# A change to a kernel

A Trainium2 kernel in raw Bass. Each change is traced through the code before it is run; then its result is given, and at the end why.

## The inputs

From the reference program:

~~~python
D_MODEL = 1024
BATCH = 1
SEQ = 256
DEPTH = 1
CHUNK = 64
N_HEADS = 8
HEAD_DIM = 64
ATTN_WIDTH = N_HEADS * HEAD_DIM
N_IDX_HEADS = 4
IDX_DIM = 64
TOPK_MAX = 256
Q_BLOCK = 128
POOL_WINDOWS = (2, 4, 8, 16)
N_POOL_GROUPS = 4
POOL_WIDTH = 512
POOL_GROUP = POOL_WIDTH // N_POOL_GROUPS
N_BRANCHES = 2
PEER_HEADS = 8
PEER_QDIM = 128
PEER_HALF = PEER_QDIM // 2
N_KEYS = 128
N_EXPERTS = N_KEYS * N_KEYS
PEER_TOPK = 16
TOKEN_BLOCK = 128
EPS = 1e-6
IN_SIZES = (ATTN_WIDTH, HEAD_DIM, HEAD_DIM, N_IDX_HEADS * IDX_DIM, IDX_DIM, N_IDX_HEADS, POOL_WIDTH, N_BRANCHES * D_MODEL)
IN_WIDTH = sum(IN_SIZES)
DEPTH_2 = 2
N_MIXERS = 2
N_A = (DEPTH_2 + 1) // N_MIXERS
N_B = DEPTH_2 // N_MIXERS
S5_WIDTH = D_MODEL
S5_GROUP = 16
S5_GROUPS = S5_WIDTH // S5_GROUP
S5_STATE = 64
S5_CHUNK = 128
S5_DT_MIN = 1e-3
S5_DT_MAX = 1e-1
HEAD_DIM_2 = D_MODEL // N_HEADS
ATTN_WIDTH_2 = N_HEADS * HEAD_DIM_2
MOBA_BLOCK = 256
MOBA_TOPK = 3
ROPE_THETA = 500000.0
ROT_DIM = HEAD_DIM_2 // 4
def setup_inputs(seed=0):
    out = dict(first_inputs(seed))
    for name, value in second_inputs(seed + 1).items():
        if name != "x":
            out[name + "_2"] = value
    return out
def setup_inputs(seed=0):
    import zlib
    import numpy as np
    out = dict(_drawn_inputs(seed))
    spreads = {}
    factors = {'g_norm1': 2.914,
     'g_q': 8.0,
     'g_k': 8.0,
     'g_ik': 4.483,
     'ffn_norm_2': 3.695,
     'mix_norm_2': 6.15,
     's5_a_re_2': 8.0,
     's5_b_re_2': 3.077,
     's5_b_im_2': 3.013,
     's5_c_re_2': 3.144,
     's5_c_im_2': 3.063,
     'moba_q_norm_2': 8.0,
     'moba_k_norm_2': 8.0}
    for name, (base, spread) in spreads.items():
        noise = np.random.default_rng([zlib.crc32(name.encode()), seed]).standard_normal(out[name].shape)
        drawn = base * np.exp(spread * noise) if base else spread * noise
        out[name] = __import__('jax').numpy.asarray(drawn.astype(out[name].dtype))
    for name, factor in factors.items():
        out[name] = (out[name] * factor).astype(out[name].dtype)
    return out
~~~

## The kernel

This version passes the check below. Parts that the changes do not touch are left out, as marked.

~~~python
from contextlib import ExitStack
import numpy as np
import concourse.bass as bass
from concourse import mybir
F32 = mybir.dt.float32
F32R = mybir.dt.float32r
U32 = mybir.dt.uint32
ALU = mybir.AluOpType
ACT = mybir.ActivationFunctionType
AX_X = mybir.AxisListType.X
P = 128
D = 1024
DC = D // P
T = 256
TT = T // P
# ... lines 16 to 23 left out
PH, PK, NKEYS = 8, 16, 128
NSLOT = PH * PK
UVB = 12
GRP = 4
# ... lines 28 to 33 stand in the diff
NPAIR = SG // 2
HALF = T // 2
MH, MD = 8, 128
ROT = MD // 8
NS = 4
SLOT = 3072
ADW = 768
# ... lines 41 to 45 left out
def unit_plan():
# ... lines 47 to 57 left out
    add("s5in", 4, 2 * DC * P)
    add("s5b", 8, 4 * 4 * P)
    add("glu", 4, 2 * DC * P)
# ... lines 61 to 67 left out
PLAN = unit_plan()
UNIT = {(name, i): u for u, (name, i, _) in enumerate(PLAN)}
# ... lines 70 to 91 left out
def build(nc, a, out):
    ctx = ExitStack()
    with ctx:
        def sb(name, shape, dt=F32):
            return ctx.enter_context(nc.sbuf_tensor(name, shape, dt))
        def sem(name):
            return ctx.enter_context(nc.semaphore(name))
        ring = sb("ring", [P, NS, SLOT])
        X = sb("X", [P, TT, D])
# ... lines 101 to 111 left out
        stat = sb("stat", [P, 16])
# ... lines 113 to 117 left out
        s5p = sb("s5p", [P, 16, NPAIR])
# ... lines 119 to 122 left out
        arena = sb("arena", [P, 28672])
# ... lines 124 to 133 left out
        def part(at, *shape):
            n = int(np.prod(shape))
            v = arena[:, at:at + n]
            if len(shape) == 2:
                v = v.rearrange("p (a b) -> p a b", b=shape[1])
            if len(shape) == 3:
                v = v.rearrange("p (a b c) -> p a b c", b=shape[1], c=shape[2])
            return v
        brow = part(0, 4, D)
# ... lines 143 to 162 left out
        tmp = part(26952, 2, 512)
# ... lines 164 to 191 left out
        Ec = part(0, NPAIR, HALF)
        Es = part(4096, NPAIR, HALF)
        et0 = part(8192, NPAIR // 2, HALF)
        et1 = part(10240, NPAIR // 2, HALF)
        cri = part(8192, 2, NPAIR, SN)
        crt = part(9216, 2, NPAIR, SN)
        cp_re = part(10240, NPAIR, SN)
        cp_im = part(10752, NPAIR, SN)
        CC = part(11264, 3, NPAIR, 2 * SN)
        gT = part(8192, DC, T)
        rrow = XN[:, 1, 0:T]
# ... lines 203 to 208 stand in the diff
        msq = part(6144, 8, MD)
        mrt = part(7168, 4, 8, ROT)
        gain_rope = part(7680, 2 * 4, TT * ROT)
        causal = part(7936, T)
# ... lines 213 to 230 left out
        bq = hpart(1280, 2, NSLOT).bitcast(U32)
        bqf = hpart(1536, 2, NSLOT)
        ei = hpart(1792, 2, NSLOT)
# ... lines 234 to 238 left out
        eidx = sb("eidx", [P, TT, NSLOT], U32)
# ... lines 240 to 243 left out
        dots = sb("dots", [P, 2 * GRP])
# ... lines 245 to 247 left out
        PB = [ctx.enter_context(nc.psum_tensor(f"PB{b}", [P, 512], F32)) for b in range(8)]
# ... lines 249 to 257 left out
        unit_done = sem("unit_done")
        half_done = sem("half_done")
        ident_ready = sem("ident_ready")
        dve_link, act_link, pool_link = sem("dve_link"), sem("act_link"), sem("pool_link")
# ... lines 262 to 280 left out
        x_done = sem("x_done")
# ... lines 282 to 285 left out
        dot_done, gelu_done, diag_done, uv_used = sem("dot_done"), sem("gelu_done"), sem("diag_done"), sem("uv_used")
        gu_done, silu_done, a_done = sem("gu_done"), sem("silu_done"), sem("a_done")
        pw_hi_done, pw_lo_done = sem("pw_hi_done"), sem("pw_lo_done")
        gu_hi_done, gu_lo_done, dn_hi_done, dn_lo_done = (sem("gu_hi_done"), sem("gu_lo_done"), sem("dn_hi_done"),
                                                          sem("dn_lo_done"))
# ... lines 291 to 298 stand in the diff
        mq_act, mq_dve = sem("mq_act"), sem("mq_dve")
        causal_ready, rope_ready = sem("causal_ready"), sem("rope_ready")
        mg_full, mg_ready = sem("mg_full"), sem("mg_ready")
        mlg_full, mL_done, mnm_ready, mexp_done, mp_ready = (sem("mlg_full"), sem("mL_done"), sem("mnm_ready"),
                                                             sem("mexp_done"), sem("mp_ready"))
# ... lines 304 to 309 stand in the diff
        def col(name):
            return cols[:, COLS[name][0]:COLS[name][1]]
        def w_chunk(u, c, k, kn=DC):
            o = (c * kn + k) * P
            return ring[:, u % NS, o:o + P]
        ffn_base = [UNIT[(f"ffn{f}", 0)] for f in range(4)]
# ... lines 316 to 331 left out
        def _(sp):
            def load(name, n, i0=0):
                for i in range(i0, i0 + n):
                    u = UNIT[(name, i)]
                    words = PLAN[u][2]
                    if u >= NS:
                        sp.wait_ge(unit_done, u - NS + 1)
                    sp.dma_start(ring[:, u % NS, 0:words], a[name][i]).then_inc(w_here[u % NS], 16)
            def load_ffn(f):
# ... lines 341 to 343 left out
                def one(j, row):
                    sp.dma_start(ring[:, (u0 + j) % NS, :], w[bass.ds(row, P), :]).then_inc(
                        w_here[(u0 + j) % NS], 16)
                if f == 0:
                    sp.wait_ge(unit_done, u0 - NS + 1)
                    one(0, 0)
                    sp.wait_ge(uv_used, TT * NSLOT)
                    first = 1
                rounds = (FU - first) // NS
                with sp.Fori(0, rounds) as i:
                    for j in range(first, first + NS):
                        sp.wait_ge(unit_done, i * NS + (u0 + j - NS + 1))
                        one(j, i * (NS * P) + (f * FU + j) * P)
                for j in range(first + rounds * NS, FU):
                    sp.wait_ge(unit_done, u0 + j - NS + 1)
# ... lines 359 to 389 left out
            load("s5in", 4)
            load("s5b", 8)
            load("glu", 4)
# ... lines 393 to 395 left out
            for i in range(12):
                u = UNIT[("qkv", i)]
                sp.wait_ge(unit_done, u - NS + 1)
# ... lines 399 to 401 left out
            for t in range(TT):
                sp.wait_ge(x_done, 4 * 7 + 2 * t + 2)
                sp.dma_start(out[t * P:(t + 1) * P, :], X[:, t, :]).then_inc(stored, 16)
            sp.wait_ge(stored, 32)
        @block.tensor
        def _(pe):
            def here(u):
                pe.wait_ge(w_here[u % NS], 16 * (u // NS + 1))
# ... lines 410 to 414 left out
            def transposes(n):
                pe.wait_ge(dg_ready, DG[n])
                for q in range(4):
                    if q == 3:
                        pe.wait_ge(hT_dve, 4 * n + 2)
                    for j in range(2):
                        for t in range(TT):
                            dc = 2 * q + j
                            mm = pe.matmul(tr_bank(n, q)[:, j * T + t * P:j * T + (t + 1) * P],
                                           lhsT=X[:, t, dc * P:(dc + 1) * P], rhs=dg[:, t, :], start=True, stop=True)
# ... lines 425 to 432 stand in the diff
                                              X[:, t, dc * P:(dc + 1) * P], ident[:, :])
                        if t:
                            mm.then_inc(tr_full, 1)
# ... lines 436 to 439 left out
                for t in range(TT):
                    mm = pe.matmul(PB[bank][:, t * P:(t + 1) * P], lhsT=ones[:, :], rhs=dg[:, t, :], start=True, stop=True)
                mm.then_inc(r_full, 1)
# ... lines 443 to 455 stand in the diff
            products = ((gu_hi, h_hi), (gu_hi, h_lo), (gu_lo, h_hi))
            def split_first(name, n, q):
                h_pair_ready(n, q)
                w_part = SPLIT[(name, 0)]
                pe.wait_ge(pw_lo_done, w_part + 1)
                for c in range(2):
# ... lines 462 to 467 left out
                    if q == 3:
                        mm.then_inc(half_done if c == 0 else unit_done, 1)
            def split_chunks(name, n, banks_free):
                for i in range(1, n):
                    w_part = SPLIT[(name, i)]
                    pe.wait_ge(pw_lo_done, w_part + 1)
                    for c in range(2):
                        banks_free(2 * i + c)
# ... lines 476 to 480 left out
                        mm.then_inc(half_done if c == 0 else unit_done, 1)
            def natural(name, src, ready=None, midway=None):
                for i in range(4):
                    if i == 2 and midway:
                        midway()
                    u = UNIT[(name, i)]
                    if ready is None:
                        here(u)
# ... lines 489 to 499 left out
                    mm.then_inc(unit_done, 1)
# ... lines 501 to 513 left out
            for i in (2, 3):
                pe.wait_ge(w_here[i], 16)
                for kk in range(4):
                    k = 4 * (i - 2) + kk
                    if kk == 3:
                        pe.wait_ge(unit_done, i)
# ... lines 520 to 522 left out
                mm.then_inc(unit_done, 1)
# ... lines 524 to 530 left out
            for i in range(2):
# ... lines 532 to 540 left out
                mm.then_inc(unit_done, 1)
            chunks("tz", 3, hT, free01(tz_done, 0))
            def gates(i0, i1):
                for i in range(i0, i1):
                    u = UNIT[("zg", i)]
                    here(u)
                    for c in range(2):
# ... lines 548 to 551 left out
                        mm.then_inc(half_done if c == 0 else unit_done, 1)
# ... lines 553 to 564 left out
            for t in range(TT):
                S = (t + 1) * P
# ... lines 567 to 594 left out
            def logits(t):
                S = (t + 1) * P
# ... lines 597 to 641 left out
            for i in range(4):
                u = UNIT[("up", i)]
                here(u)
                for c in range(2):
# ... lines 646 to 648 left out
                    for b, src in enumerate((yat, ypT)):
                        for k in range(4):
                            mm = pe.matmul(PB[c][:, b * T:(b + 1) * T], lhsT=w_chunk(u, c, 4 * b + k),
                                           rhs=src[:, k, :], start=(k == 0), stop=(k == 3))
                    mm.then_inc(half_done if c == 0 else unit_done, 1)
# ... lines 654 to 666 left out
            for i in range(4):
                u = UNIT[("pq", i)]
                here(u)
                for c in range(2):
# ... lines 671 to 673 left out
                    for k in range(DC):
                        mm = pe.matmul(PB[c][:, 0:T], lhsT=w_chunk(u, c, k), rhs=hT[:, k, :],
                                       start=(k == 0), stop=(k == DC - 1))
                    mm.then_inc(half_done if c == 0 else unit_done, 1)
# ... lines 678 to 680 left out
            pe.wait_ge(x_done, 4)
            for t in range(TT):
                for n in range(2):
                    clear(2 + 2 * t + n)
                for n in range(t * NSLOT, (t + 1) * NSLOT):
                    pe.wait_ge(diag_done, n + 1)
                    for h in range(2):
# ... lines 688 to 693 stand in the diff
                def gate_up(j, i=0):
                    pe.wait_ge(gu_lo_done, i * NS + (a0 + j + 1))
                    pe.wait_ge(a_done, i * NS + (a0 + j + 1))
                    for b in range(2):
# ... lines 698 to 704 left out
                def down(j, i=0, stop=False):
# ... lines 706 to 715 left out
                    mm.then_inc(unit_done, 1)
# ... lines 717 to 748 left out
            for q in range(4):
                split_first("s5in", N_S5, q)
            root_row(N_S5, 4)
            split_chunks("s5in", 4, lambda c: pe.wait_ge(u_done, c - 1) if c >= 2 else None)
            pe.wait_ge(u_done, 8)
            pe.wait_ge(x_done, 12)
            pe.wait_ge(tab_ready, 2)
            def s5_in(i):
                half, q = i // 8, i % 8
                u = UNIT[("s5b", i // 2)]
# ... lines 759 to 765 stand in the diff
                        mm = pe.matmul(bu_bank(i, b)[:, j * P:(j + 1) * P], lhsT=ring[:, u % NS, o:o + P],
                                       rhs=uT[:, q, half * HALF:(half + 1) * HALF], start=True, stop=True)
                    if b == 0 and q % 2 == 1:
                        continue
                if q % 2 == 0:
                    mm.then_inc(bu_full, 1)
                else:
                    mm.then_inc(unit_done, 1)
            def s5_out(i):
                q = i % 8
                pe.wait_ge(o_ready, i + 1)
                for j in range(4):
                    for m, (c, o) in enumerate(((0, 0), (1, 1), (2, 2), (2, 3))):
                        mm = pe.matmul(PB[6 + i % 2][32 * j:32 * j + 32, 0:HALF],
                                       lhsT=CC[:, c, 4 * q + j, :], rhs=s5w[:, 4 + 4 * (i % 2) + o, j, :],
                                       start=False, stop=(m == 3), skip_group_check=True)
                mm.then_inc(y_full, 1)
            def s5_skip(i):
                half, q = i // 8, i % 8
                if i >= 2:
                    pe.wait_ge(y_done, i - 1)
                pe.matmul(PB[6 + i % 2][:, 0:HALF], lhsT=dskip[:, q, :], rhs=uT[:, q, half * HALF:(half + 1) * HALF],
                          start=True, stop=False, skip_group_check=True)
            s5_in(0)
            s5_in(1)
            pe.wait_ge(dskip_ready, 8)
            for i in range(16):
# ... lines 793 to 801 stand in the diff
            ffn(2)
            def qkv_pair(m, q):
                w_part = SPLIT[("qkv", 2 * m + q // 2)]
# ... lines 805 to 811 left out
                if q % 2:
                    mm.then_inc(unit_done, 1)
# ... lines 814 to 834 left out
            def moba_logits(t, h, bank, o):
                S = (t + 1) * P
# ... lines 837 to 893 left out
        def _(dve):
            v = nc.vector
            count = Count()
            def tell(ins, s):
                ins.then_inc(s, 1)
                dve.wait_ge(s, count.up(s))
            def note(ins, s):
                ins.then_inc(s, 1)
                count.up(s)
            def link(ins):
                tell(ins, dve_link)
# ... lines 905 to 951 left out
            def split_next_block(f):
                dve.wait_ge(gu_hi_done, FU * f + 1)
                v.tensor_tensor(gu_lo[:, 0, :], ring[:, ffn_base[f] % NS, 0:2 * D], gu_hi[:, 0, :].bitcast(F32),
                                ALU.subtract).then_inc(gu_lo_done, 1)
            def trail(name, i):
                p = SPLIT[(name, i)]
                dve.wait_ge(pw_hi_done, p + 1)
                v.tensor_tensor(gu_lo[:, p % 2, :], ring[:, UNIT[(name, i)] % NS, 0:2 * D],
                                gu_hi[:, p % 2, :].bitcast(F32), ALU.subtract).then_inc(pw_lo_done, 1)
# ... lines 961 to 964 left out
            def ada_ring(i):
                dve.wait_ge(w_here[i], 16)
                for kk in range(4):
                    ins = v.scalar_tensor_tensor(out=acc(i // 2), in0=ring[:, i, kk * ADW:(kk + 1) * ADW],
# ... lines 969 to 971 left out
            def ada_halves(e0, e1):
                for e in range(e0, e1):
# ... lines 974 to 978 left out
                    for kk in range(2):
                        k = 4 * (i % 2) + 2 * (e % 2) + kk
                        ins = v.scalar_tensor_tensor(out=acc(i // 2), in0=ada_half(e)[:, kk * ADW:(kk + 1) * ADW],
# ... lines 982 to 999 left out
            dt_, mag, f1, f16, f128 = (s5p[:, i, :] for i in range(5))
# ... lines 1001 to 1030 left out
            dve.wait_ge(unit_done, 4)
# ... lines 1032 to 1064 left out
            dve.wait_ge(unit_done, UNIT[("nat", 1)] + 1)
            for t in range(TT):
                src = PB[4 + t]
# ... lines 1068 to 1082 left out
            for h0, h1, b in ((0, 8, 0), (8, 10, 1), (10, 12, 2)):
                zt = zq[:, :, h0:h1, :]
                gb = rows[:, b * HD:(b + 1) * HD].unsqueeze(1).unsqueeze(1).broadcast_to([P, TT, h1 - h0, HD])
                ins = v.tensor_tensor(zt, zt, gb, ALU.mult)
# ... lines 1087 to 1091 left out
            for t in range(TT):
                S = (t + 1) * P
# ... lines 1094 to 1117 left out
            def a2_row():
# ... lines 1119 to 1121 left out
                for m in range(2):
                    dve.wait_ge(g2_full, m + 1)
                    row = brow[:, 2, m * 512:(m + 1) * 512]
# ... lines 1125 to 1132 left out
            def softmax_out(base, t, Lt, S):
                dve.wait_ge(exp_done, base + t + 1)
                link(v.reciprocal(rmax[:, t, 3, :], rmax[:, t, 2, :]))
                tell(v.tensor_tensor(Lt[:, :, 0:S], Lt[:, :, 0:S],
                                     rmax[:, t, 3, :].unsqueeze(2).broadcast_to([P, NH, S]), ALU.mult), p_ready)
            for t in range(TT):
                S = (t + 1) * P
                Lv = (L, L1)[t].rearrange("p (jj hf r) s -> p jj hf r s", jj=2, hf=2)
                def masks(g, dst, S=S, t=t, Lv=Lv):
                    r, jj = g % 2, g // 2
                    src = PB[2 + g][:, :].rearrange("p (a s) -> p a s", a=2)[:, :, 0:S]
                    tell(v.tensor_tensor(Lv[:, jj, :, r, 0:S], src,
                                         maskb[:, t, 0:S].unsqueeze(1).broadcast_to([P, 2, S]), ALU.add), L_done)
# ... lines 1146 to 1160 left out
            for dc in range(DC):
# ... lines 1162 to 1164 left out
                else:
                    dve.wait_ge(unit_done, UNIT[("up", i)] + 1)
                link(v.tensor_tensor(tmp[:, 0, 0:T], PB[c][:, 0:T], sg[:, dc, :], ALU.mult))
                link(v.tensor_tensor(tmp[:, 1, 0:T], PB[c][:, T:2 * T], sg[:, DC + dc, :], ALU.mult))
                tell(v.tensor_tensor(mixT[:, dc, :], tmp[:, 0, 0:T], tmp[:, 1, 0:T], ALU.add), mixT_done)
                for i in ((), (0,), (1,), (2, 3))[dc // 2] if dc % 2 else ():
                    u = UNIT[("wo", i)]
# ... lines 1172 to 1182 stand in the diff
                        dve.wait_ge(t0_full, T0_ORDER.index(name) + 1)
                    else:
                        dve.wait_ge(unit_done, last + 1)
                    for n in range(2):
                        xs = X[:, t, n * 512:(n + 1) * 512]
                        note(v.scalar_tensor_tensor(out=xs, in0=PB[2 + 2 * t + n][:, :], scalar=scale if scale else stat[:, 12 + t:13 + t],
                                                    in1=xs, op0=ALU.mult, op1=ALU.add), x_done)
                dve.wait_ge(x_done, count.n[x_done.name])
            residual_plain(1.0, "wo", UNIT[("wo", 3)])
# ... lines 1192 to 1194 left out
            def h2_rows():
                dve.wait_ge(tr_full, 8)
                for t in range(TT):
                    link(v.scalar_tensor_tensor(out=XN[:, t, :], in0=X[:, t, :], scalar=stat[:, 6 + t:7 + t],
                                                in1=brow[:, 2, :], op0=ALU.mult, op1=ALU.mult))
                    tell(v.tensor_tensor(XN[:, t, :], XN[:, t, :], brow[:, 1, :], ALU.add), h2_ready)
            def top16(vals, idx, src):
                link(v.max(vals[:, 0:8], src))
                link(v.max_index(idx[:, 0:8], vals[:, 0:8], src))
                wk = work[:, 0:src.shape[1]]
                link(v.match_replace(out=wk, in_to_replace=vals[:, 0:8], in_values=src, imm_value=GONE))
                link(v.max(vals[:, 8:16], wk))
                link(v.max_index(idx[:, 8:16], vals[:, 8:16], wk))
            def route(k, step):
                t, h = divmod(k, PH)
                hs = slice(h * PK, (h + 1) * PK)
                if step < 2:
                    if step == 0:
                        dve.wait_ge(sc_done, h + 1)
                    half = 2 * h + step
                    top16(tv[:, half, :], ti[:, half, :], sco[:, t, half, :])
                    link(v.tensor_copy(tif[:, half, :], ti[:, half, :]))
# ... lines 1217 to 1223 left out
                else:
# ... lines 1225 to 1227 left out
                    for b in range(2):
                        link(v.tensor_tensor(oneh[:, :, :], bqf[:, b, hs].unsqueeze(2).broadcast_to([P, PK, PK]),
                                             iota16[:, :].unsqueeze(1).broadcast_to([P, PK, PK]), ALU.is_equal))
                        link(v.tensor_tensor(oneh[:, :, :], oneh[:, :, :],
                                             tif[:, 2 * h + b, :].unsqueeze(1).broadcast_to([P, PK, PK]), ALU.mult))
# ... lines 1233 to 1240 left out
            def gathered(g, meanwhile):
                o = GRP * (g % 2)
                t = g * GRP // NSLOT
                gt = gate[:, t, :, :].rearrange("p h k -> p (h k)")
                for i in range(GRP):
                    n = GRP * g + i
# ... lines 1247 to 1252 left out
                dve.wait_ge(gelu_done, g + 1)
                for i in range(GRP):
                    weigh(GRP * g + i, o + i, gt)
            def weigh(n, o, gt):
                slot = n % NSLOT
                v.tensor_scalar(diag(n), ident[:, :], gl[:, o:o + 1], gt[:, slot:slot + 1], ALU.mult,
                                ALU.mult).then_inc(diag_done, 1)
            def gathered_singly(g):
                t = g * GRP // NSLOT
                gt = gate[:, t, :, :].rearrange("p h k -> p (h k)")
                for i in range(GRP):
                    n, o = GRP * g + i, GRP * (g % 2) + i
                    u = uv[n % UVB]
# ... lines 1266 to 1290 stand in the diff
                    dve.wait_ge(gu_hi_done, i * NS + (a0 + j + 1))
                    v.tensor_tensor(gu_lo[:, j % 2, :], ring[:, (u0 + j) % NS, 0:2 * D], gu_hi[:, j % 2, :].bitcast(F32),
                                    ALU.subtract).then_inc(gu_lo_done, 1)
                def split_down(j, i=0):
                    dve.wait_ge(dn_hi_done, i * NS + (a0 + j + 1))
                    v.tensor_tensor(dn_lo[:, j % 2, :], ring[:, (u0 + j) % NS, 2 * D:3 * D],
                                    dn_hi[:, j % 2, :].bitcast(F32), ALU.subtract).then_inc(dn_lo_done, 1)
# ... lines 1298 to 1300 left out
                def activation(j, i=0):
# ... lines 1302 to 1306 left out
                    dve.wait_ge(unit_done, i * NS + (u0 + j - 1))
                    v.tensor_copy(a_hi[:, j % 2, :], act_a[:, :]).then_inc(a_hi_done, 1)
                    dve.wait_ge(a_hi_done, i * NS + (a0 + j + 1))
                    v.tensor_tensor(a_lo[:, j % 2, :], act_a[:, :], a_hi[:, j % 2, :].bitcast(F32),
                                    ALU.subtract).then_inc(a_done, 1)
# ... lines 1312 to 1322 left out
                link(v.tensor_scalar(stat[:, 12:14], stat[:, 6:8], 0.5, None, ALU.mult))
# ... lines 1324 to 1353 left out
            def s5_tables(j):
# ... lines 1355 to 1375 left out
                elif 15 <= j < 18:
                    cre, cim = (s5p[:, b, :].unsqueeze(2).broadcast_to([P, NPAIR, SN]) for b in (8, 9))
# ... lines 1378 to 1381 left out
                    elif j == 16:
                        link(v.tensor_tensor(cp_re, crt[:, 0, :, :], crt[:, 1, :, :], ALU.subtract))
# ... lines 1384 to 1387 left out
                elif 18 <= j < 20:
                    b = j - 18
                    pr, cs = slice(64 * b, 64 * b + 64), slice(SN * b, SN * (b + 1))
                    link(v.tensor_copy(CC[pr, 0, :, cs], cp_re[pr]))
                    link(v.tensor_scalar(CC[pr, 1, :, cs], cp_re[pr], -1.0, None, ALU.mult))
                    tell(v.tensor_scalar(CC[pr, 2, :, cs], cp_im[pr], -1.0, None, ALU.mult), tab_ready)
# ... lines 1394 to 1396 left out
            for c in range(DC):
                if c % 2 == 0 and 2 <= c <= 4:
                    trail("s5in", c // 2 + 1)
                if c % 2 == 0:
                    dve.wait_ge(half_done, HALVES[("s5in", c // 2)] + 1)
                else:
                    dve.wait_ge(unit_done, UNIT[("s5in", c // 2)] + 1)
                tell(v.tensor_tensor(uT[:, c, :], PB[c % 2][:, 0:T], rrow, ALU.mult), u_done)
            dve.wait_ge(tab_ready, 2)
            for i in range(16):
                half, q = i // 8, i % 8
                if q % 2 == 0:
                    dve.wait_ge(bu_full, half * 4 + q // 2 + 1)
                else:
                    dve.wait_ge(unit_done, UNIT[("s5b", i // 2)] + 1)
# ... lines 1412 to 1424 stand in the diff
                if i == 8:
                    dve.wait_ge(last_kept, 16)
                    wr, wi = s5p[:, 14, :], s5p[:, 15, :]
                    v.tensor_tensor(t0, wr, c128, ALU.mult)
                    link(v.tensor_tensor(t1, wi, s128, ALU.mult))
                    v.tensor_tensor(t2, wr, s128, ALU.mult)
# ... lines 1431 to 1445 stand in the diff
            split_next_block(1)
            residual_plain(1.0, "s5out", UNIT[("s5out", 3)])
            ffn(1)
            ffn(2)
            head(N_MOBA)
            def keep_second_tile(m):
                dve.wait_ge(unit_done, UNIT[("qkv", 2 * m + 1)] + 1)
                tell(v.tensor_scalar(qkv[:, 1, 4 * m:4 * m + 4, :],
                                     PB[3 + 2 * (m % 2)][:, :].rearrange("p (h d) -> p h d", h=4), stat[:, 7:8], None,
                                     ALU.mult), mq_dve)
            def turn_heads(m):
# ... lines 1457 to 1460 left out
                c1, s2, c2, s1 = (gain_rope[:, 4 * (m // 2) + k, :].rearrange("p (t r) -> p t r", t=TT).unsqueeze(2)
                                  .broadcast_to([P, TT, 4, ROT]) for k in range(4))
# ... lines 1463 to 1467 left out
                link(v.tensor_tensor(x1, r[0], r[1], ALU.subtract))
                ins = v.tensor_tensor(x2, r[2], r[3], ALU.add)
                if m == 3:
                    tell(ins, qk_ready)
                else:
                    link(ins)
# ... lines 1474 to 1487 left out
            for m in range(4):
# ... lines 1489 to 1499 left out
                if m == 1:
                    head_roots(0)
                    for part_ in (0, 1):
                        zk = qkv[:, :, 4 * part_:4 * part_ + 4, :]
                        rk = hstat[:, 2, 8 * part_:8 * part_ + 8].rearrange("p (t h) -> p t h", t=TT)
                        ins = v.tensor_tensor(zk, zk, rk.unsqueeze(3).broadcast_to([P, TT, 4, MD]), ALU.mult)
# ... lines 1506 to 1520 left out
            def moba_max(t):
                S = (t + 1) * P
# ... lines 1523 to 1531 left out
            def moba_share(t):
                S = (t + 1) * P
# ... lines 1534 to 1558 left out
        def _(act):
            s = nc.scalar
            count = Count()
            def tell(ins, sm):
                ins.then_inc(sm, 1)
                act.wait_ge(sm, count.up(sm))
            act.dma_start(cols[:, :], a["cols"]).then_inc(cols_here, 16)
            act.dma_start(X[:, :, :], a["x"].rearrange("(t p) d -> p t d", p=P)).then_inc(x_here, 16)
# ... lines 1567 to 1580 left out
            def norm(n):
                if n:
                    tell(s.activation(stat[:, 14:15], ones[:, 0:1], ACT.Sqrt), act_link)
                if n:
                    act.wait_ge(x_done, 4 * n - 2)
# ... lines 1586 to 1621 left out
            act.wait_ge(unit_done, UNIT[("nat", 1)] + 1)
            for t in range(TT):
                tell(s.copy(zq[:, t, 0:NH, :], PB[2 + t][:, :].rearrange("p (h d) -> p h d", h=NH)), natq_out)
            def wait_chunk(name, i, c):
                if c == 0:
                    act.wait_ge(half_done, HALVES[(name, i)] + 1)
                else:
                    act.wait_ge(unit_done, UNIT[(name, i)] + 1)
# ... lines 1630 to 1640 left out
            def relus(t):
                S = (t + 1) * P
# ... lines 1643 to 1645 left out
                for r in range(2):
                    src = PB[2 + 2 * t + r][:, :].rearrange("p (a s) -> p a s", a=2)[:, :, 0:S]
# ... lines 1648 to 1702 left out
            def gelus(g):
                o = GRP * (g % 2)
                act.wait_ge(dot_done, GRP * g + GRP)
                s.activation(gl[:, o:o + GRP], dots[:, o:o + GRP], ACT.Gelu).then_inc(gelu_done, 1)
# ... lines 1707 to 1713 stand in the diff
                        s.activation(gl[:, o:o + 1], dots[:, o:o + 1], ACT.Gelu).then_inc(gelu_done, 1)
                    continue
                gelus(g)
                if g % 4 == 2 and g // 4 + LEAD < NUNIT:
                    gate_exp(g // 4 + LEAD)
            def ffn(f):
# ... lines 1720 to 1725 left out
                def lead_down(j, i=0):
                    act.wait_ge(unit_done, i * NS + (u0 + j - 1))
# ... lines 1728 to 1731 left out
                if f == 0:
                    act.wait_ge(uv_used, TT * NSLOT)
# ... lines 1734 to 1756 left out
            def s5_gelu(i):
                half, q = i // 8, i % 8
                act.wait_ge(y_full, i + 1)
# ... lines 1760 to 1763 left out
            for i in range(16):
                q = i % 8
                if i < 8:
                    act.wait_ge(w_ready, i + 1)
# ... lines 1768 to 1772 left out
            for c in range(DC):
                wait_chunk("glu", c // 2, c % 2)
# ... lines 1775 to 1783 left out
            def keep_first_tile(m):
                act.wait_ge(unit_done, UNIT[("qkv", 2 * m + 1)] + 1)
# ... lines 1786 to 1838 left out
        def _(pool):
            g = nc.gpsimd
            count = Count()
            def tell(ins, sm):
                ins.then_inc(sm, 1)
                pool.wait_ge(sm, count.up(sm))
            def link(ins):
                tell(ins, pool_link)
# ... lines 1847 to 1854 left out
            src, dst = pT, pw0
            for st in range(4):
                d = 1 << st
                lo = 2 * d - 1
                link(g.tensor_tensor(dst[:, st:4, lo:PW], src[:, st:4, lo:PW], src[:, st:4, lo - d:PW - d], ALU.add))
                src, dst = dst, (pw1 if dst is pw0 else pw0)
# ... lines 1861 to 1865 left out
            tell(g.tensor_tensor(pw0[:, :, 0:T], pw0[:, :, 0:T], pT[:, :, 16:PW], ALU.subtract), mixp_ready)
            for k in range(NUNIT):
                t, h = divmod(k, PH)
                pool.wait_ge(route_ready, k + 1)
                for i in range(PK):
                    n = k * PK + i
                    j = n % UVB
                    if n >= UVB:
                        pool.wait_ge(uv_used, n - UVB + 1)
                    elif n == 6:
                        pool.wait_ge(h2_ready, TT)
                    elif n == 7:
                        pool.wait_ge(unit_done, UNIT[("pq", 2)] + 1)
                    elif n == 10:
                        pool.wait_ge(sc_full, PH)
                    g.indirect_dma_start(uv[j].rearrange("p a d -> p (a d)"), None, a["uv"],
                                         bass.IndirectOffsetOnAxis(ap=eidx[:, t, h * PK + i:h * PK + i + 1],
# ... lines 1883 to 1888 stand in the diff
                if i == 0:
                    pool.wait_ge(tab_ready, 2)
                pool.wait_ge(w_ready, i + 1)
                if i >= 2:
                    pool.wait_ge(y_full, i - 1)
# ... lines 1894 to 1899 stand in the diff
            pool.wait_ge(w_ready, 16)
            for k in range(2):
                first = GAIN_AT[k]
                for j, (c, o) in enumerate(((0, 0), (1, ROT), (0, ROT), (1, 0))):
                    ins = g.tensor_tensor(gain_rope[:, 4 * k + j, :].rearrange("p (t r) -> p t r", t=TT), rope[:, :, c, :],
                                          rows[:, first + o:first + o + ROT].unsqueeze(1).broadcast_to([P, TT, ROT]),
                                          ALU.mult)
                    if k and j == 3:
                        tell(ins, rope_ready)
                    else:
                        link(ins)
# ... lines 1911 to 1994 left out
~~~

## The check

Each version is built for the chip and then run in the instruction-level simulator with its race detector on. The run must end, and the outputs must be finite and agree with the reference within bounds. A version can fail by a data race, a semaphore race, a deadlock, NaN or inf, wrong values, a read of memory that it has not written, or a refusal by the build. The simulator fills memory that was never written with NaN and refuses most reads of bytes that still belong to an earlier tile.

## Change 1, to the kernel above

~~~diff
--- before.py
+++ after.py
@@ -28,6 +28,7 @@
 LEAD = 2
 NUNIT = TT * PH
 NGRP = TT * NSLOT // GRP
+SINGLES = 2
 FF = 2816
 FU = FF // P
 SG, SP_, SN = 64, 64, 16
@@ -203,6 +204,7 @@
         dskip = XN[:, 0, :].rearrange("p (c k) -> p c k", k=P)
         s5w = part(16384, 16, 4, HALF)
         W_AT = (2, 14)
+        decay = (part(26624, NPAIR // 2, HALF), part(14336, NPAIR // 2, HALF))
         uT = part(24576, DC, T)
         yT = part(26624, DC, T)
         qkv = part(0, TT, 24, MD)
@@ -291,8 +293,8 @@
         prod_done, a_hi_done = sem("prod_done"), sem("a_hi_done")
         hs_act, hs_dve = sem("hs_act"), sem("hs_dve")
         ang_ready, trig_ready, s5p_ready = sem("ang_ready"), sem("trig_ready"), sem("s5p_ready")
-        tab_ready, tab_built = sem("tab_ready"), sem("tab_built")
-        u_done, bu_full, v_parts = sem("u_done"), sem("bu_full"), sem("v_parts")
+        tab_ready, tab_built, decay_ready = sem("tab_ready"), sem("tab_built"), sem("decay_ready")
+        u_done, bu_full = sem("u_done"), sem("bu_full")
         w_ready, o_ready, y_full, y_done = sem("w_ready"), sem("o_ready"), sem("y_full"), sem("y_done")
         last_kept, dskip_ready = sem("last_kept"), sem("dskip_ready")
         sig_done, g2_done = sem("sig_done"), sem("g2_done")
@@ -304,6 +306,7 @@
         mpt_full, mpt_act, mpt_dve = sem("mpt_full"), sem("mpt_act"), sem("mpt_dve")
         mav_full, mav_act, mav_dve = sem("mav_full"), sem("mav_act"), sem("mav_dve")
         mqT_full, mqT_act, mqT_dve = sem("mqT_full"), sem("mqT_act"), sem("mqT_dve")
+        last_half, o_dve = sem("last_half"), sem("o_dve")
         stored = sem("stored")
         def bu_bank(i, b):
             return PB[(2, 4, 0)[i % 3] + b]
@@ -425,8 +428,9 @@
                     mm.then_inc(tr_full, 1)
             def transposes_plain(n, then=lambda: None):
                 for t in range(TT):
-                    pe.wait_ge(x_done, 4 * n - 2 + 2 * t)
                     for q in range(4):
+                        if q % 2 == 0:
+                            pe.wait_ge(x_done, 4 * n - 3 + 2 * t + q // 2)
                         for j in range(2):
                             dc = 2 * q + j
                             mm = pe.transpose(tr_bank(n, q)[:, j * T + t * P:j * T + (t + 1) * P],
@@ -443,13 +447,13 @@
             def clear(b):
                 pe.matmul(PB[b][:, :], lhsT=zeros[:, :], rhs=zeros[:, :].unsqueeze(1).broadcast_to([P, 4, P]),
                           start=True, stop=False, skip_group_check=True)
-            def chunks(name, n, src, banks_free):
+            def chunks(name, n, src, banks_free, begun=0):
                 for i in range(n):
                     u = UNIT[(name, i)]
                     here(u)
                     for c in range(2):
                         banks_free(2 * i + c)
-                        for k in range(DC):
+                        for k in range(begun if i + c == 0 else 0, DC):
                             mm = pe.matmul(PB[c][:, 0:T], lhsT=w_chunk(u, c, k), rhs=src[:, k, :],
                                            start=(k == 0), stop=(k == DC - 1))
                         mm.then_inc(half_done if c == 0 else unit_done, 1)
@@ -688,6 +692,8 @@
                         mm = pe.matmul(PB[2 + 2 * t + h][:, :], lhsT=diag(n),
                                        rhs=uv[n % UVB][:, 1, h * 512:(h + 1) * 512], start=False, stop=False,
                                        skip_group_check=True)
+                        if n == TT * NSLOT - 1 and h == 0:
+                            mm.then_inc(last_half, 1)
                     mm.then_inc(uv_used, 1)
             def ffn(f):
                 n, u0, a0 = N_FFN[f], ffn_base[f], FU * f
@@ -759,7 +765,7 @@
                 if q % 2 == 0:
                     here(u)
                 if i >= 3:
-                    pe.wait_ge(v_parts, i - 2)
+                    pe.wait_ge(w_ready, i - 2)
                 for b in range(2):
                     for j in range(4):
                         o = (((q % 2) * 2 + b) * 4 + j) * P
@@ -793,9 +799,16 @@
                 if i + 2 < 16:
                     s5_in(i + 2)
                 s5_skip(i)
+                if i == 15:
+                    u = UNIT[("glu", 0)]
+                    here(u)
+                    pe.wait_ge(y_done, 15)
+                    for k in range(DC - 1):
+                        pe.matmul(PB[0][:, 0:T], lhsT=w_chunk(u, 0, k), rhs=gT[:, k, :], start=(k == 0), stop=False)
+                    pe.wait_ge(o_dve, 1)
                 s5_out(i)
             pe.wait_ge(y_done, 16)
-            chunks("glu", 4, gT, lambda c: pe.wait_ge(sig_done, c - 1) if c >= 2 else None)
+            chunks("glu", 4, gT, lambda c: pe.wait_ge(sig_done, c - 1) if c >= 2 else None, begun=DC - 1)
             pe.wait_ge(g2_done, 8)
             natural("s5out", yT)
             ffn(1)
@@ -1172,11 +1185,13 @@
                     dve.wait_ge(w_here[u % NS], 16 * (u // NS + 1))
                     wv = ring[:, u % NS, 0:2 * D].rearrange("p (a b) -> p a b", b=D)
                     tell(v.tensor_tensor(wv, wv, brow[:, 0, :].unsqueeze(1).broadcast_to([P, 2, D]), ALU.mult), wo_scaled)
+            def residual_part(row, t, n, scratch):
+                xs, sc = X[:, t, n * 512:(n + 1) * 512], scratch[:, n * 512:(n + 1) * 512]
+                link(v.tensor_tensor(sc, PB[2 + 2 * t + n][:, :], brow[:, row, n * 512:(n + 1) * 512], ALU.mult))
+                tell(v.tensor_tensor(xs, xs, sc, ALU.add), x_done)
             def residual_row(row, t, scratch):
                 for n in range(2):
-                    xs, sc = X[:, t, n * 512:(n + 1) * 512], scratch[:, n * 512:(n + 1) * 512]
-                    link(v.tensor_tensor(sc, PB[2 + 2 * t + n][:, :], brow[:, row, n * 512:(n + 1) * 512], ALU.mult))
-                    tell(v.tensor_tensor(xs, xs, sc, ALU.add), x_done)
+                    residual_part(row, t, n, scratch)
             def residual_plain(scale, name, last):
                 for t in range(TT):
                     if t == 0:
@@ -1266,25 +1281,29 @@
                     dve.wait_ge(uv_here[n % UVB], 16 * (n // UVB + 1))
                     v.tensor_tensor_reduce(out=u[:, 0, :], in0=u[:, 0, :], in1=XN[:, t, :], scale=1.0, scalar=0.0,
                                            op0=ALU.mult, op1=ALU.add, accum_out=dots[:, o:o + 1]).then_inc(dot_done, 1)
-                    dve.wait_ge(gelu_done, g + i + 1)
+                    dve.wait_ge(gelu_done, NGRP - SINGLES + n - GRP * (NGRP - SINGLES) + 1)
                     weigh(n, o, gt)
             for k in range(LEAD):
                 for step in range(4):
                     route(k, step)
                 if k == 0:
                     h2_rows()
-            for g in range(NGRP - 1):
+            for g in range(NGRP - SINGLES):
                 k, step = divmod(g, PK // GRP)
                 gathered(g, lambda: route(k + LEAD, step) if k + LEAD < NUNIT else None)
                 if g == NGRP - 8:
                     dve.wait_ge(uv_used, NSLOT)
                     residual_row(3, 0, XN[:, 0, :])
-            gathered_singly(NGRP - 1)
+            for g in range(NGRP - SINGLES, NGRP):
+                gathered_singly(g)
             dve.wait_ge(diag_done, TT * NSLOT)
             count.n[diag_done.name] = TT * NSLOT
+            dve.wait_ge(uv_used, TT * NSLOT - 1)
+            dve.wait_ge(last_half, 1)
+            last = tmp.rearrange("p a b -> p (a b)")
+            residual_part(3, 1, 0, last)
             dve.wait_ge(uv_used, TT * NSLOT)
-            link(v.tensor_copy(stat[:, 10:11], stat[:, 9:10]))
-            residual_row(3, 1, tmp.rearrange("p a b -> p (a b)"))
+            residual_part(3, 1, 1, last)
             def ffn(f):
                 n, u0, a0 = N_FFN[f], ffn_base[f], FU * f
                 def split_gate_up(j, i=0):
@@ -1412,13 +1431,13 @@
                 re = bu_bank(i, 0)[:, :].rearrange("p (j s) -> p j s", j=4)
                 im = bu_bank(i, 1)[:, :].rearrange("p (j s) -> p j s", j=4)
                 ec, es = Ec[:, 4 * q:4 * q + 4, :], Es[:, 4 * q:4 * q + 4, :]
-                vr, vi, m0, m1 = (s5w[:, k, :, :] for k in (0, 1, 12, 13))
-                v.tensor_tensor(vr, re, ec, ALU.mult)
+                m0, m1 = (s5w[:, k, :, :] for k in (12, 13))
+                v.tensor_tensor(m1, re, es, ALU.mult)
                 v.tensor_tensor(m0, im, es, ALU.mult)
-                v.tensor_tensor(vi, im, ec, ALU.mult)
-                tell(v.tensor_tensor(m1, re, es, ALU.mult), v_parts)
-                v.tensor_tensor(vr, vr, m0, ALU.add)
-                link(v.tensor_tensor(vi, vi, m1, ALU.subtract))
+                v.tensor_tensor(re, re, ec, ALU.mult)
+                link(v.tensor_tensor(im, im, ec, ALU.mult))
+                v.tensor_tensor(re, re, m0, ALU.add)
+                link(v.tensor_tensor(im, im, m1, ALU.subtract))
                 if i >= 2:
                     dve.wait_ge(o_ready, i - 1)
                     dve.wait_ge(last_kept, min(2 * (i - 1), 16))
@@ -1431,15 +1450,26 @@
                     link(v.tensor_tensor(dt_, wi, c128, ALU.mult))
                     v.tensor_tensor(wr, t0, t1, ALU.subtract)
                     link(v.tensor_tensor(wi, t2, dt_, ALU.add))
-                for b, vv in ((0, vr), (1, vi)):
+                    v.tensor_tensor(wr, wr, mag, ALU.mult)
+                    link(v.tensor_tensor(wi, wi, mag, ALU.mult))
+                if half:
+                    pairs_ = slice(4 * q, 4 * q + 4)
+                    v.tensor_tensor(re[:, :, 0], re[:, :, 0], s5p[:, 14, pairs_], ALU.add)
+                    link(v.tensor_tensor(im[:, :, 0], im[:, :, 0], s5p[:, 15, pairs_], ALU.add))
+                if half == 0 and q % 4 == 0:
+                    dve.wait_ge(decay_ready, q // 4 + 1)
+                factor = decay[q // 4][:, 4 * (q % 4):4 * (q % 4) + 4, :].rearrange("p j s -> p (j s)")
+                for b, vv in ((0, re), (1, im)):
                     ww = s5w[:, W_AT[i % 2] + b, :, :]
-                    for j in range(4):
-                        pair = 4 * q + j
-                        init = 0.0 if half == 0 else s5p[:, 14 + b, pair:pair + 1]
-                        ins = v.tensor_tensor_scan(ww[:, j, :], mag[:, pair:pair + 1].broadcast_to([P, HALF]), vv[:, j, :],
-                                                   init, ALU.mult, ALU.add)
-                        if b == 1 and j == 3:
-                            tell(ins, w_ready)
+                    ins = v.tensor_tensor_scan(ww.rearrange("p j s -> p (j s)"), factor, vv.rearrange("p j s -> p (j s)"),
+                                               0.0, ALU.mult, ALU.add)
+                    if b == 1:
+                        tell(ins, w_ready)
+                if i == 15:
+                    dve.wait_ge(y_full, 14)
+                    wr, wi = (s5w[:, W_AT[1] + b, :, :] for b in range(2))
+                    v.tensor_tensor(s5w[:, 10, :, :], wr, es, ALU.mult)
+                    tell(v.tensor_tensor(s5w[:, 11, :, :], wi, ec, ALU.mult), o_dve)
             for c in range(DC):
                 dve.wait_ge(sig_done, c + 1)
                 tell(v.tensor_tensor(yT[:, c, :], yT[:, c, :], gT[:, c, :], ALU.mult), g2_done)
@@ -1707,7 +1737,7 @@
             for k in range(1, LEAD):
                 gate_exp(k)
             for g in range(NGRP):
-                if g == NGRP - 1:
+                if g >= NGRP - SINGLES:
                     for i in range(GRP):
                         o = GRP * (g % 2) + i
                         act.wait_ge(dot_done, GRP * g + i + 1)
@@ -1883,6 +1913,13 @@
                                                                    axis=0)).then_inc(uv_here[j], 16)
             pool.wait_ge(tab_built, 2)
             pool.dma_start(cri, a["s5c"]).then_inc(c_here, 16)
+            for k in range(2):
+                if k == 0:
+                    pool.wait_ge(x_done, 12)
+                else:
+                    pool.wait_ge(unit_done, UNIT[("s5in", 3)] + 1)
+                link(g.tensor_copy(decay[k], s5p[:, 1, 16 * k:16 * k + 16].unsqueeze(2).broadcast_to([P, 16, HALF])))
+                tell(g.memset(decay[k][:, :, 0:1], 0.0), decay_ready)
             for i in range(16):
                 q = i % 8
                 ec, es = Ec[:, 4 * q:4 * q + 4, :], Es[:, 4 * q:4 * q + 4, :]
@@ -1894,6 +1931,9 @@
                 wr, wi = (s5w[:, W_AT[i % 2] + b, :, :] for b in range(2))
                 o = [s5w[:, 4 + 4 * (i % 2) + k, :, :] for k in range(4)]
                 g.tensor_tensor(o[0], wr, ec, ALU.mult)
+                if i == 15:
+                    tell(g.tensor_tensor(o[1], wi, es, ALU.mult), o_ready)
+                    continue
                 g.tensor_tensor(o[1], wi, es, ALU.mult)
                 g.tensor_tensor(o[2], wr, es, ALU.mult)
                 tell(g.tensor_tensor(o[3], wi, ec, ALU.mult), o_ready)
~~~

### Trace

**Step 1. Hunks in order.**
- `SINGLES = 2`: the last two gather groups run one slot at a time.
- `decay`: two arena views, words 26624–28671 and 14336–16383.
- Semaphores: `v_parts` leaves; `decay_ready`, `last_half` and `o_dve` arrive.
- `transposes_plain`: one `x_done` wait per half row instead of per row.
- `chunks(..., begun)`: skips the first k steps of chunk 0.
- `last_half`: increment on the n = 255, h = 0 matmul.
- `s5_in`: waits `w_ready` instead of `v_parts`.
- i = 15 on PE: seven early glu matmuls into PB[0], then an `o_dve` wait.
- `residual_part`: split from `residual_row`; the last residual starts after `last_half`; the `stat[:, 10:11]` copy goes.
- S5 on DVE: products in place in PSUM, one scan per component, two of the last four output products.
- Act: singles for g >= 62. Pool: builds `decay`, omits two products at i = 15.

**Step 2. Counts of the single groups.** TT*NSLOT = 256 and NGRP = 64. Groups 0–61 give 62 gelu increments. For n = 248 the wait is 62 + 248 - 248 + 1 = 63; for n = 252 it is 67; for n = 255 it is 70. Act increments once per slot for g = 62 and 63, ending at 62 + 8 = 70. Its `dot_done` waits run 249 to 256. The `continue` skips `gate_exp` at g = 62, where 15 + 2 = 17 is not below 16 anyway. g = 56, the row-0 residual, is still inside range(62).

**Step 3. Can a single slot overwrite a live `dots`, `gl` or `diag`?** g = 62 uses columns 0–3, last used by g = 60, whose `weigh` calls precede the new dots on DVE; Act writes `gl` only after those dots. For `diag(n)`, `uv_here` of n follows Pool's wait `uv_used >= n - 11`, so use n - 12 is finished. The definition of `diag` is left out, but the old single group relied on the same distance.

**Step 4. Last residual.** DVE waits `uv_used` 255 and `last_half` 1. Matmuls complete in program order, as the Trainium skill's tensor engine page states, so PB[4] is final while PE may be writing PB[5]: different banks. The second part waits 256 before PB[5]. Both parts use `tell`, so `x_done` still gains two. The scratch `tmp` is written while slot 255 % 12 = 3 is still read by h = 1; where `uv[3]` lies is left out. The removed copy touched `stat[:, 10:11]`; no printed line reads that column.

**Step 5. Half-row transposes.** The waits are 4n-3, 4n-2 for t = 0 and 4n-1, 4n for t = 1. Residual order is (t0,n0), (t0,n1), (t1,n0), (t1,n1). Queues q = 0, 1 read dc 0–3, columns 0–511; q = 2, 3 read the rest. Data is ready each time. Could a transpose bank still be under a residual read? At 4n-3 DVE may be reading PB[3], at 4n-1 PB[5]. The body of `tr_bank` is left out, so q = 0, 1 landing on PB[3] can be neither shown nor excluded.

**Step 6. Decay tables.** NPAIR = 32, so each table is 16 × 128 = 2048 words. `CC` is 3 × 32 × 32 = 3072 words from 11264 and ends at 14336; `s5w` starts at 16384: `decay[1]` fits exactly between them. `uT` ends at 26624, where `decay[0]` starts and runs to the arena's end, 28672. It overlaps `tmp` and `yT`. Pool writes it after `x_done` 12, past the printed residual through `tmp`. `yT` belongs to the glu stage: chunk 0 cannot finish before `y_done` 16, which follows the last scan. The memset of column 0 comes after a `link`, and `decay_ready` 1 and 2 are awaited at i = 0 and i = 4. Earlier tenants of words 14336 up are not printed; the wait on the last s5in unit precedes that write. Nothing that finishes s5in waits on `decay_ready`, so no cycle arises.

**Step 7. Scan arithmetic.** The flattened scan meets factor 0 at the first column of each pair, so state restarts at v[0]. In half 1, v[0] has first gained `mag` times the rotated state: at i = 8 `wr` and `wi` are multiplied by `mag` under a `link`. Old: mag*init + v[0]; new: 0*state + (v[0] + mag*init). These agree. The slice for q = 7 is `decay[1]`, pairs 12–15, 512 contiguous words.

**Step 8. PSUM operands in place.** `m1` and `m0` are taken before `re` and `im` are overwritten. Each instruction has one PSUM input: re with `es`, then re with `m0`, then re with `s5p`; each scan reads `vv` beside SBUF `factor`. The skill's PSUM page allows one PSUM tensor input and fp32 writes. A linked instruction separates the products, sums, injection and scans, so no dependent read is unwaited.

**Step 9. Bank reuse.** `s5_in(3)` reuses the bank of i = 0 and waits `w_ready` 1, raised by the second scan of i = 0; `s5_in(15)` waits 13, scan 12 done. Scan i - 1 at PE iteration i needs `o_ready` i - 2 and Act's `last_kept` copies, which hang on earlier scans and outputs, so no deadlock.

**Step 10. Early glu.** i = 14 used PB[0] and PB[1], since 14 % 3 = 2. `y_done` 15 implies outputs and scans 0–14 finished, so PB[0] is free; i = 15 sits in PB[2] and PB[3]. It also gives gT rows 0–6 in both halves, and k runs 0–6. `start` occurs at k = 0; `chunks` resumes at k = 7 with start False, and the matmuls between go to PB[7], whose clears leave PB[0] alone. The glu unit needs s5b unit 4 done, which precedes i = 15.

**Step 11. Shared last outputs.** At i = 15 Pool writes slots 8 and 9, DVE slots 10 and 11. DVE's `y_full` 14 covers output 13, the slots' last reader; Pool has the same threshold. PE needs `o_ready` 16 and `o_dve` 1. DVE can reach `o_dve` while PE is blocked, as output 13 is already issued. The skipped Pool lines hold nothing but the two products, `o[1]`, which the branch issues itself, and the replaced increment.

**Step 12. Weighing.** No printed line yields a fault. The riskiest access is the early transpose write beside the residual's reads, whose bank map is left out; the riskiest visible one, PB[0] for glu, is closed by `pe.wait_ge(y_done, 15)`. The forecast is a pass, with a bank or arena race as the remaining possibility.

Verdict before the run: it passes the check (chance of passing: 70 in 100).

### Result

The version failed with a data race.

~~~text
RaceCondition: Single-core race (core 0)
WRITE(arena) without proper synchronization with prior op READ(arena) which is DVE instruction #1953, but this WRITE is only synchronized with DVE instructions through #1952.
Prior Instruction I-8305 : DVE TensorTensor wait:S[y_full]>=14 out=[dt.float32@arena_set+21504:[[28672, 128], [1, 512]]] in=[dt.float32@arena_set+23552:[[28672, 128], [1, 512]], dt.float32@arena_set+7680:[[28672, 128], [1, 512]]] op=AluOpType.mult 
Current Instruction I-11455 :  PL TensorTensor wait:S[w_ready]>=16 out=[dt.float32@arena_set+7680:[[28672, 128], [1, 32]]] in=[dt.float32@rope_set:[[64, 128], [32, 2], [1, 16]], dt.float32@rows_set+320:[[448, 128], [0, 2], [1, 16]]] op=AluOpType.mult  update:S[pool_link]++1
~~~

## Trying a fix

The prior read is DVE's: output 21504 is `s5w` slot 10, input 23552 slot 14, and input 7680 is `Es` at 4096 + 28 * 128, so this is `wr * es` at i = 15. The racing write is Pool's first `gain_rope` product, also at 7680. Before the change DVE's last table read preceded the final scan, so `pool.wait_ge(w_ready, 16)` covered it. The change's `if i == 15:` block on DVE reads `es` and `ec` after that scan, instruction #1952. Pool's own wait on `o_ready` covers only its own products. The write must follow DVE's late products. `o_dve`, raised by the second of them, already says so; delaying `w_ready` instead would hold back Pool's half of the outputs. No other printed wait shows the same slip.

~~~diff
--- before.py
+++ after.py
@@ -1938,5 +1938,5 @@
                 g.tensor_tensor(o[2], wr, es, ALU.mult)
                 tell(g.tensor_tensor(o[3], wi, ec, ALU.mult), o_ready)
-            pool.wait_ge(w_ready, 16)
+            pool.wait_ge(o_dve, 1)
             for k in range(2):
                 first = GAIN_AT[k]
~~~

Count 1 of `o_dve` comes from the product after the reported read, so Pool's writes to `gain_rope` follow both. Pool has already waited for `w_ready` 16 inside the loop. DVE needs only `y_full` 14, whose matmuls use Pool outputs finished earlier, so no cycle arises. `causal` also lies over `Es`, and its writer is left out; likely it follows this wait on Pool. A later bank or arena race is the remaining risk. Chance of passing: 88 in 100.

The patched version passed the check.

The pass confirms that `o_dve` 1 orders the rope writes behind DVE's read; the patched version was not run on a chip. It is a cure that keeps the shared products and gives up the overlap of Pool's rope writes with DVE's last two products, of which only the `es` one needed the order. That the writer of `causal` follows this wait on Pool was a guess at left-out lines, which the run does not prove.

## Why change 1 failed

A semaphore count orders only what comes up to its increment, and the Trainium skill's overview states that engines run in parallel unless a semaphore stands between them. Before the change Pool computed all four output products itself and waited on `o_ready` before the rope writes. VectorE is strict FIFO, so `o_dve` covers both late products. A chip has the same unordered pair (not run).

The trace in hindsight. Step 11 stopped short, though what it states holds. It checked the slots written at i = 15 and the readers of `o_dve`, but never asked who next overwrites `es` and `ec`, the operands that moved to DVE.

No step visited `pool.wait_ge(w_ready, 16)` below the Pool loop, which had served as "DVE is finished with the tables". The printed `Es`, `gain_rope` and the rope loop show the overlap. `ec` at q = 7 ends before word 4096, so only the `es` product collides with the rope writes.

Step 12's "No printed line yields a fault" is therefore false. The counts of step 2, the decay extents of step 6, the bank reuse of step 9 and the `y_done` 15 argument of step 10 hold. Step 5's open bank question showed no failure: the patched version passed with those transposes unchanged.

To carry over. When a change moves a read to another engine or behind a semaphore increment, find the next writer of every operand's bytes, aliased views included, and check that it still follows the moved read, by its own wait or an explicit drain, or through a chain of waits.
